# A change to a kernel

A Trainium2 kernel in raw Bass. Each change is traced through the code before it is run; then its result is given, and at the end why.

## The inputs

From the reference program:

~~~python
D_MODEL = 1024
BATCH = 1
SEQ = 256
DEPTH = 2
HEAD_DIM = 64
ROT_DIM = HEAD_DIM // 4
ROPE_THETA = 500000.0
ATTN_SCALE = HEAD_DIM ** -0.5
EPS = 1e-6
NEG_INF = -1e30
MOBA_HEADS = 8
FOX_HEADS = 8
MOBA_BLOCK = 256
MOBA_TOPK = 3
MOBA_Q_CHUNK = 64
FOX_Q_BLOCK = 128
A_W = MOBA_HEADS * HEAD_DIM
B_W = FOX_HEADS * HEAD_DIM
EVEN_COLS = 3 * A_W + 4 * B_W + FOX_HEADS
EVEN_MIX_WIDTH = A_W + B_W
SWA_Q_HEADS = 16
SWA_KV_HEADS = 2
SWA_WINDOW = 128
ODD_COLS = (SWA_Q_HEADS + 2 * SWA_KV_HEADS) * HEAD_DIM
ODD_MIX_WIDTH = SWA_Q_HEADS * HEAD_DIM
PEER_HEADS = 8
PEER_N_KEYS = 128
PEER_N_EXPERTS = PEER_N_KEYS * PEER_N_KEYS
PEER_TOPK = 16
PEER_QUERY_DIM = 128
PEER_TOKEN_CHUNK = 128
N_EVEN = (DEPTH + 1) // 2
N_ODD = DEPTH // 2
kernel_name = "hybrid_moba_fox_swa_peer"
_drawn_inputs = setup_inputs
def setup_inputs(seed: int = 0) -> dict:
    key = jax.random.key(seed)
    ks = jax.random.split(key, 20)
    f32 = jnp.float32
    def nrm(k, shape, scale):
        return jax.random.normal(k, shape, f32) * scale
    def gain(k, shape):
        return 1.0 + 0.05 * jax.random.normal(k, shape, f32)
    return {
        "x": jax.random.normal(ks[0], (BATCH, SEQ, D_MODEL), f32),
        "attn_norm": gain(ks[1], (DEPTH, D_MODEL)),
        "ffn_norm": gain(ks[2], (DEPTH, D_MODEL)),
        "ev_w_in": nrm(ks[3], (N_EVEN, D_MODEL, EVEN_COLS), D_MODEL ** -0.5),
        "ev_forget_bias": 2.0 + 0.1 * jax.random.normal(ks[4], (N_EVEN, FOX_HEADS), f32),
        "ev_q_norm_a": gain(ks[5], (N_EVEN, HEAD_DIM)),
        "ev_k_norm_a": gain(ks[6], (N_EVEN, HEAD_DIM)),
        "ev_q_norm_b": gain(ks[7], (N_EVEN, HEAD_DIM)),
        "ev_k_norm_b": gain(ks[8], (N_EVEN, HEAD_DIM)),
        "ev_w_out": nrm(ks[9], (N_EVEN, EVEN_MIX_WIDTH, D_MODEL), EVEN_MIX_WIDTH ** -0.5),
        "od_w_in": nrm(ks[10], (N_ODD, D_MODEL, ODD_COLS), D_MODEL ** -0.5),
        "od_q_norm": gain(ks[11], (N_ODD, HEAD_DIM)),
        "od_k_norm": gain(ks[12], (N_ODD, HEAD_DIM)),
        "od_sinks": nrm(ks[13], (N_ODD, SWA_Q_HEADS), 0.5),
        "od_w_out": nrm(ks[14], (N_ODD, ODD_MIX_WIDTH, D_MODEL), ODD_MIX_WIDTH ** -0.5),
        "peer_w_query": nrm(ks[15], (DEPTH, D_MODEL, PEER_HEADS * PEER_QUERY_DIM), D_MODEL ** -0.5),
        "peer_sub_keys": nrm(ks[16], (DEPTH, PEER_HEADS, 2, PEER_N_KEYS, PEER_QUERY_DIM // 2),
                             (PEER_QUERY_DIM // 2) ** -0.5),
        "peer_down": nrm(ks[17], (DEPTH, PEER_N_EXPERTS, D_MODEL), D_MODEL ** -0.5),
        "peer_up": nrm(ks[18], (DEPTH, PEER_N_EXPERTS, D_MODEL), 0.25),
    }
def setup_inputs(seed=0):
    import zlib
    import numpy as np
    out = dict(_drawn_inputs(seed))
    spreads = {}
    factors = {'ev_q_norm_a': 2.922,
     'ev_k_norm_a': 2.998,
     'ev_q_norm_b': 3.061,
     'ev_k_norm_b': 3.222,
     'od_q_norm': 4.161,
     'od_k_norm': 4.321,
     'od_sinks': 32.042}
    for name, (base, spread) in spreads.items():
        noise = np.random.default_rng([zlib.crc32(name.encode()), seed]).standard_normal(out[name].shape)
        drawn = base * np.exp(spread * noise) if base else spread * noise
        out[name] = __import__('jax').numpy.asarray(drawn.astype(out[name].dtype))
    for name, factor in factors.items():
        out[name] = (out[name] * factor).astype(out[name].dtype)
    return out
~~~

## The kernel

This version passes the check below. Parts that the changes do not touch are left out, as marked.

~~~python
from contextlib import ExitStack
import concourse.bass as bass
from concourse import mybir
ALU = mybir.AluOpType
ACT = mybir.ActivationFunctionType
F32 = mybir.dt.float32
BF16 = mybir.dt.bfloat16
U32 = mybir.dt.uint32
AX_X = mybir.AxisListType.X
P = 128
D = 1024
KT = D // P
HD = 64
HEADS = 16
EPS = 1e-6
NEG_INF = -1e30
BIG = 3.0e38
SCALE = HD ** -0.5
ROT = 8
CW = 512
PH = 8
TK = 16
NK = 128
EXPERTS = NK * NK
STAGES = [(0, 0), (0, 1), (1, 0), (1, 1)]
RING = 8
DIAGS = RING
WSLOTS = 2
AUGW = HD + 2
C_ID, C_M0, C_TRI, C_ONES, C_M1, C_COS, C_SIN, C_IOTA, C_EPS, C_END = 0, 128, 384, 512, 640, 896, 912, 928, 944, 945
CHUNKS = [[(CW * c, CW) for c in range(7)] + [(7 * CW, 8)], [(0, CW), (CW, CW), (2 * CW, 256)]]
UNITS = PH * TK // RING
AHEAD = 2
PIECE_CHUNKS = [{"proj0": (0, 1), "proj1": (2, 3, 4), "proj2": (5, 6, 7)},
                {"proj0": (0,), "proj1": (1,), "proj2": (2,)}]
FRONT = ["norm", "turn", "proj0", "proj1", "proj2", "heads", "attn0", "attn1", "attn2", "attn3", "out",
         "ffn", "wq0", "wq1", "topk0", "topk1", "topk2", "topk3"]
SIDE = [("proj", 1, c) for c in (6, 2, 5, 0)]
EARLY = SIDE[2:]
def schedule():
    steps = [("front", 0, "norm"), ("front", 0, "turn"), ("chunks", 0, (0,)), ("front", 1, "norm"),
             ("chunks", 0, (1,)), ("front", 1, "turn"), ("chunks", 0, (2, 3, 4, 5, 6, 7))]
    steps += [("front", 0, p) for p in ("heads", "attn", "out", "ffn", "wq0", "wq1", "topk0")]
    steps += [("chunks", 1, (5, 0, 1)), ("first dots",), ("chunks", 1, (3, 4, 7))]
    for s in range(4):
        steps.append(("open", s))
        if s == 0:
            pieces = [[(0, "topk1")], [(0, "topk2")], [(0, "topk3")]]
            pieces += [[(1, p) for p in ps] for ps in [[p] for p in FRONT[5:11]] + [["ffn", "wq0"]] +
                       [[p] for p in FRONT[13:]]]
            ends = [0, 1, 2] + list(range(3, 15))
        elif s < 3:
            pieces = [[(s + 1, p) for p in ps] for ps in [FRONT[0:3], FRONT[3:5]] + [[p] for p in FRONT[5:11]] +
                      [["ffn", "wq0"]] + [[p] for p in FRONT[13:]]]
            ends = list(range(1, 15))
        else:
            pieces, ends = [], []
        at = 0
        for end, ps in zip(ends, pieces):
            if end > at:
                steps.append(("units", s, at, end))
            steps += [("front", f, p) for f, p in ps]
            at = end
        steps += [("units", s, at, UNITS - AHEAD)] * (at < UNITS - AHEAD) + [("close", s)]
    return steps
def companion(s, j):
    return (SIDE[j // KT], j % KT) if s == 0 else (None, None)
def attn_heads(piece):
    return (0, HEADS) if piece == "attn" else (4 * int(piece[4]), 4 * int(piece[4]) + 4)
def head_span(l, c):
    if l == 0:
        return {0: (0, 8, 0), 1: (8, 8, 1), 3: (16, 8, 2), 4: (24, 8, 3)}.get(c)
    return ((0, 8, 0), (8, 8, 0), (16, 2, 1))[c]
def bank_uses():
    mm, tp, chunks = [], [], []
    def take(*uses):
        for use in uses:
            chunks.append(use)
            if use not in SIDE:
                mm.append(use)
    for step in SCHEDULE:
# ... lines 82 to 87 left out
        _, s, piece = step
# ... lines 89 to 91 left out
        elif piece in PIECE_CHUNKS[l]:
# ... lines 93 to 102 left out
        elif piece == "out":
            tp += [("att", s, i) for i in range(2)]
            take(*[("out", s, c) for c in range(2)])
        elif piece == "ffn":
            tp += [("h2", s, i) for i in range(2)]
        elif piece in ("wq0", "wq1"):
            c = int(piece[2])
            take(("wq", s, c))
            tp += [("pq", s, g) for g in (2 * c, 2 * c + 1)]
            mm += [("sc", s, 0)] * (c == 0)
        elif piece in ("topk0", "topk1", "topk2") and (s, piece) != (0, "topk0"):
            mm.append(("sc", s, int(piece[4]) + 1))
    return mm, tp, chunks
SCHEDULE = schedule()
def q_head(layer, j):
    return j if layer == 1 or j < 8 else 16 + j - 8
def k_head(layer, j):
    return 16 + j // 8 if layer == 1 else 8 + j if j < 8 else 24 + j - 8
def k_rows(layer, j):
    return HD if layer == 1 or j < 8 else AUGW
class Banks:
    def __init__(self, full, free, tensors, uses):
        self.full, self.free, self.tensors = full, free, tensors
        self.number = {u: n for n, u in enumerate(uses)}
    def bank(self, use):
        return self.tensors[self.number[use] % 2]
    def freed(self, use):
        return self.free[self.number[use] % 2]
    def wait_room(self, eng, use):
        n = self.number[use]
        if n >= 2:
            eng.wait_ge(self.free[n % 2], n // 2)
    def wait_full(self, eng, use):
        eng.wait_ge(self.full, self.number[use] + 1)
    def wait_evacuated(self, eng, use):
        n = self.number[use]
        eng.wait_ge(self.free[n % 2], n // 2 + 1)
def build(nc, x_in, consts, attn_norm, ffn_norm, w_in0, fbias, head_gains0, w_out0, w_in1,
          head_gains1, sinks, w_out1, w_query, keys_t, down, up, out):
    ctx = ExitStack()
    with ctx:
        def sb(name, shape, dt=F32):
            return ctx.enter_context(nc.sbuf_tensor(name, shape, dt))
        def sem(name):
            return ctx.enter_context(nc.semaphore(name))
# ... lines 148 to 152 left out
        iota = cst[:, C_IOTA:C_IOTA + TK]
# ... lines 154 to 176 left out
        onehot = probs[:, 0, :].rearrange("p (a b) -> p a b", a=TK)
        probs_t = sb("probs_t", [P, 2, 2 * P])
        ids = sb("ids", [P, 4 * PH * TK], U32)
        gates = sb("gates", [P, 4 * PH * TK])
        down_ids = sb("down_ids", [P, 2, RING], U32)
        up_ids = sb("up_ids", [P, 2, RING], U32)
        dots = sb("dots", [P, RING])
# ... lines 184 to 190 left out
        rstd = sb("rstd", [P, 1])
        head_ss = sb("head_ss", [P, 8])
        rope_tmp = raw[:, 0:4 * 18 * ROT].rearrange("p (a h r) -> p a h r", a=4, h=18)
        fz = sb("fz", [P, 2, 4, 8])
        log_f = sb("log_f", [P, 2, 8])
        neg_max = sb("neg_max", [P, HEADS])
        row_sum = sb("row_sum", [P, HEADS])
        sink_e = sb("sink_e", [P, HEADS])
        neg_sink = sb("neg_sink", [P, HEADS])
        top_v = sb("top_v", [P, 4, TK])
        top_i = sb("top_i", [P, 4, TK], U32)
        rest = sb("rest", [P, TK * TK])
        cand = sb("cand", [P, TK * TK])
        best_v = sb("best_v", [P, PH, TK])
        best_i = sb("best_i", [P, TK], U32)
        top_if = sb("top_if", [P, 4, TK])
        half_i = sb("half_i", [P, TK], U32)
        half_f = sb("half_f", [P, TK])
        id_1 = sb("id_1", [P, TK])
        id_2 = sb("id_2", [P, TK])
        g_sum = sb("g_sum", [P, 2])
        def bank(name):
            return ctx.enter_context(nc.psum_tensor(name, [P, CW], F32))
        acc = [bank("acc0"), bank("acc1")]
        mm_banks = [bank("mm0"), bank("mm1")]
        tp_banks = [bank("tp0"), bank("tp1")]
        o_banks = [bank("o0"), bank("o1")]
        consts_in = sem("consts_in")
        x_in_sem = [sem("x_in0"), sem("x_in1")]
        attn_gain_in = sem("attn_gain_in")
# ... lines 221 to 239 left out
        best_ready, gexp_ready, ids_ready = sem("best_ready"), sem("gexp_ready"), sem("ids_ready")
# ... lines 241 to 251 left out
        mm = Banks(mm_full, mm_free, mm_banks, mm_uses)
# ... lines 253 to 256 left out
        def banks_of(use):
            return side if use in SIDE else mm
        def early_rows(i):
            return up_rows[:, 4 * i:4 * i + 4, :].rearrange("p k (b n) -> p (k b) n", n=CW)
        def chunk_cols(use):
            kind, s, c = use
            return CHUNKS[STAGES[s][0]][c] if kind == "proj" else (CW * c, CW)
        def chunk_source(use):
            kind, s, c = use
            l = STAGES[s][0]
            a, w = chunk_cols(use)
            m = {"proj": (w_in0, w_in1), "out": (w_out0, w_out1), "wq": (w_query[0], w_query[1])}[kind][l]
            return m[:, a:a + w].rearrange("(kt p) n -> p kt n", p=P)
        def qk_group(s, g):
            l = STAGES[s][0]
            if g < 4:
                return [(q_head(l, j), j, k_rows(l, j)) for j in range(4 * g, 4 * g + 4)]
            if l == 0:
                return [(k_head(l, j), j, k_rows(l, j)) for j in range(4 * (g - 4), 4 * (g - 4) + 4)]
            return [(16 + i, i, HD) for i in range(2)]
        def v_cols(l, j):
            return slice(HD * j, HD * j + HD) if l == 0 else slice(HD * (j // 8), HD * (j // 8) + HD)
        def wait_residual(eng, s):
            for c in range(2):
                mm.wait_evacuated(eng, ("out", s, c))
        block = ctx.enter_context(nc.Block())
        @block.sync
        def _(sp):
            def layer_loads(l):
                sp.dma_start(gain_ffn[:, :], ffn_norm[l].partition_broadcast(P)).then_inc(norms_in, 16)
                sp.dma_start(keys[:, :, :], keys_t[:, l]).then_inc(keys_in, 16)
            def gain_load(l):
                sp.dma_start(gain_attn[:, :], attn_norm[l].partition_broadcast(P)).then_inc(attn_gain_in, 16)
            sp.dma_start(x[:, 0, :], x_in[0:P, :]).then_inc(x_in_sem[0], 16)
            gain_load(0)
            for n, use in enumerate(slot_list):
                if use == ("proj", 2, 0):
                    sp.wait_ge(h2_ready, 2)
                    mm.wait_full(sp, ("sc", 1, 3))
                    gain_load(1)
                    layer_loads(1)
# ... lines 298 to 313 left out
        def _(pool):
            def gather(table, rows, id_column, k, landed):
                pool.indirect_dma_start(
                    out=rows[:, k, :], out_offset=None, in_=table,
                    in_offset=bass.IndirectOffsetOnAxis(ap=id_column, axis=0)).then_inc(landed[k], 16)
            def slot(n, k, parity, table, rows, ids_now, staged, used, landed):
                if not (isinstance(n, int) and n <= 0):
                    pool.wait_ge(used, RING * n + k + 1 - RING)
                    pool.sem_inc(slots_claimed, 1)
                if k == 0:
                    nc.gpsimd.tensor_copy(ids_now[:, parity, :], ids[:, bass.ds(RING * n, RING)]).then_inc(staged, 1)
                    pool.wait_ge(staged, n + 1)
                    pool.sem_inc(slots_claimed, 1)
                gather(table, rows, ids_now[:, parity, k:k + 1], k, landed)
            def down_slot(n, k, parity):
                slot(n, k, parity, down, down_rows, down_ids, down_staged, dots_done, down_in)
            def up_slot(n, k, parity):
                slot(n, k, parity, up, up_rows, up_ids, up_staged, up_done, up_in)
            def head(g, last=False):
                if not last:
                    pool.wait_ge(ids_ready, g + 2)
                for half in range(2):
                    n = 2 * g + half
                    for k in range(RING):
                        if not last:
                            down_slot(n + AHEAD, k, half)
                        up_slot(n, k, half)
            pool.wait_ge(ids_ready, 1)
            for n in range(AHEAD):
                for k in range(RING):
# ... lines 344 to 350 left out
        def _(act):
            def evacuate(banks, use, dst, src):
                banks.wait_full(act, use)
                nc.scalar.copy(dst, src).then_inc(banks.freed(use), 1)
            def transposed(kind, s, dst=act_t):
                for i in range(2):
                    evacuate(tp, (kind, s, i), dst[:, 4 * i:4 * i + 4, :],
                             tp.bank((kind, s, i))[:, :].rearrange("p (a b) -> p a b", a=4))
            def projection(use):
                _, s, c = use
                l, t = STAGES[s]
                banks = banks_of(use)
                b = banks.bank(use)
                heads_of = b[:, :].rearrange("p (h d) -> p h d", d=HD)
                if l == 1 and c == 2:
                    banks.wait_full(act, use)
                    nc.scalar.copy(v[:, t, 0:P], b[:, P:2 * P])
                    evacuate(banks, use, aug[:, 16:18, 0:HD], heads_of[:, 0:2, :])
                elif head_span(l, c):
                    a, n, _ = head_span(l, c)
                    evacuate(banks, use, aug[:, a:a + n, 0:HD], heads_of)
                elif c in (2, 5):
                    i = c // 5
                    evacuate(banks, use, v[:, t, CW * i:CW * i + CW], b[:, :])
                elif c == 6:
                    banks.wait_full(act, use)
                    nc.scalar.activation(gate[:, t, :], b[:, :], ACT.Exp, scale=-1.0).then_inc(banks.freed(use), 1)
                if head_span(l, c):
                    a, n, _ = head_span(l, c)
                    banks.wait_evacuated(act, use)
                    nc.scalar.activation(squares[:, 0:n, :], aug[:, a:a + n, 0:HD], ACT.Square).then_inc(squares_ready, 1)
                    act.wait_ge(head_ss_ready, norm_no[use] + 1)
                    nc.scalar.activation(head_ss[:, 0:n], head_ss[:, 0:n], ACT.Sqrt, scale=1.0 / HD,
                                         bias=eps).then_inc(head_rms_ready, 1)
            def front(s, piece):
                l, t = STAGES[s]
                nkeys = (t + 1) * P
                if piece == "norm":
# ... lines 389 to 394 left out
                    elif s:
                        act.wait_ge(ids_ready, PH * s)
                    nc.scalar.activation(h_attn, x[:, t, :], ACT.Square, accum_out=sumsq[:, :]).then_inc(ss1_ready, 1)
                    act.wait_ge(ss1_ready, s + 1)
                    nc.scalar.activation(rms[:, :], sumsq[:, :], ACT.Sqrt, scale=1.0 / D, bias=eps).then_inc(rms1_ready, 1)
                elif piece == "turn":
                    if s >= 2:
# ... lines 402 to 406 left out
                elif piece == "heads":
                    if s == 1:
                        act.wait_ge(ids_ready, PH)
                    if l == 0:
                        act.wait_ge(fz_ready, s + 1)
                        nc.scalar.activation(fz[:, t, 2, :], fz[:, t, 1, :], ACT.Exp).then_inc(fe_ready, 1)
                        act.wait_ge(fe_ready, s + 1)
                        nc.scalar.activation(fz[:, t, 3, :], fz[:, t, 2, :], ACT.Ln, bias=1.0).then_inc(fln_ready, 1)
                    for g in range(8 if l == 0 else 5):
                        heads = qk_group(s, g)
# ... lines 417 to 422 left out
                elif piece.startswith("attn"):
                    first, end = attn_heads(piece)
                    def transposed_probs(j):
                        if j >= 2 or s:
                            act.wait_ge(pv_done, HEADS * s + j - 1)
                        evacuate(tp, ("PT", s, j), probs_t[:, j % 2, 0:nkeys], tp.bank(("PT", s, j))[:, 0:nkeys])
                        use, k = companion(s, j)
                        if k == KT - 1:
                            projection(use)
                    for j in range(first, end):
                        mm.wait_evacuated(act, ("S", s, j))
                        nc.scalar.activation(probs[:, j % 2, 0:nkeys], probs[:, j % 2, 0:nkeys], ACT.Exp,
                                             scale=-1.0, bias=neg_max[:, j:j + 1],
                                             accum_out=row_sum[:, j:j + 1]).then_inc(probs_ready, 1)
                        if j > first:
                            transposed_probs(j - 1)
                        if l == 1 and j % 8 == 7:
                            i = j // 8
                            act.wait_ge(sink_in_ready, 2 * t + i + 1)
                            nc.scalar.activation(sink_e[:, 8 * i:8 * i + 8], sink_e[:, 8 * i:8 * i + 8],
                                                 ACT.Exp).then_inc(sink_e_ready, 1)
                    transposed_probs(end - 1)
                elif piece == "out":
                    mm.wait_full(act, ("proj", s, len(CHUNKS[l]) - 1))
                    transposed("att", s)
                elif piece == "ffn":
                    wait_residual(act, s)
                    nc.scalar.activation(queries, x[:, t, :], ACT.Square, accum_out=sumsq[:, :]).then_inc(ss2_ready, 1)
                    act.wait_ge(ss2_ready, s + 1)
                    nc.scalar.activation(rms[:, :], sumsq[:, :], ACT.Sqrt, scale=1.0 / D, bias=eps).then_inc(rms2_ready, 1)
                    mm.wait_full(act, ("out", s, 1))
                    transposed("h2", s)
                elif piece in ("wq0", "wq1"):
                    c = int(piece[2])
                    evacuate(mm, ("wq", s, c), queries[:, CW * c:CW * c + CW], mm.bank(("wq", s, c))[:, :])
                    for g in (2 * c, 2 * c + 1):
                        evacuate(tp, ("pq", s, g), q_t[0:HD, 4 * g:4 * g + 4, :],
                                 tp.bank(("pq", s, g))[0:HD, :].rearrange("p (a b) -> p a b", a=4))
                elif piece.startswith("topk"):
                    b = int(piece[4])
                    pair = best_v[:, 2 * b:2 * b + 2, :]
                    act.wait_ge(best_ready, 4 * s + b + 1)
                    nc.scalar.activation(pair, pair, ACT.Exp).then_inc(gexp_ready, 1)
            def gelu(u):
                act.wait_ge(dots_done, RING * (u + 1))
                nc.scalar.activation(gelus[:, :], dots[:, :], ACT.Gelu).then_inc(gelu_done, 1)
            def unit(u, with_down=True):
                act.wait_ge(w_ready, u + 1)
                if not (isinstance(u, int) and u == 0):
                    act.wait_ge(diag_ready, RING * u)
                nc.scalar.copy(w_now[:, :], gates[:, bass.ds(RING * u, RING)]).then_inc(w_taken, 1)
                act.wait_ge(w_taken, u + 1)
                for k in range(RING):
                    if not (isinstance(u, int) and RING * u + k + 1 - DIAGS <= 0):
                        act.wait_ge(up_done, RING * u + k + 1 - DIAGS)
                    nc.scalar.activation(diags[:, k, :], ident, ACT.Copy, scale=w_now[:, k:k + 1]).then_inc(diag_ready, 1)
                if with_down:
                    gelu(u + AHEAD)
# ... lines 481 to 483 left out
            act.dma_start(sink[:, :], sinks.partition_broadcast(P)).then_inc(small_in, 16)
            act.dma_start(f_bias[:, :], fbias.partition_broadcast(P)).then_inc(small_in, 16)
            act.wait_ge(consts_in, 16)
            for step in SCHEDULE:
                if step[0] == "front":
                    front(*step[1:])
                elif step[0] == "chunks":
                    for c in step[2]:
                        projection(("proj", step[1], c))
                elif step[0] == "first dots":
                    for u in range(AHEAD):
                        gelu(u)
                elif step[0] == "units":
                    s, a, b = step[1:]
                    a, b = UNITS * s + a, UNITS * s + b
                    if a == 0:
                        unit(0)
                        a = 1
                    if b - a > 1:
                        with act.Fori(a, b) as u:
                            unit(u)
                    elif b > a:
                        unit(a)
                elif step[0] == "close":
                    s = step[1]
                    for u in range(UNITS * (s + 1) - AHEAD, UNITS * (s + 1)):
                        unit(u, with_down=s < 3)
                    act.wait_ge(up_done, PH * TK * (s + 1))
                    for c in range(2):
                        nc.scalar.copy(x[:, STAGES[s][1], CW * c:CW * c + CW], acc[c][:, :]).then_inc(x_out_ready, 1)
        @block.tensor
        def _(pe):
            def transposes(kind, s, src):
                for i in range(2):
                    use = (kind, s, i)
                    tp.wait_room(pe, use)
                    for k in range(4):
                        last = nc.tensor.transpose(tp.bank(use)[:, k * P:(k + 1) * P],
                                                   src[:, (4 * i + k) * P:(4 * i + k + 1) * P], ident)
                    last.then_inc(tp_full, 1)
            def project(use, tiles=range(KT)):
# ... lines 525 to 539 left out
                if k == KT - 1:
                    last.then_inc(banks.full, 1)
            def key_scores(s, g):
                use = ("sc", s, g)
                tp.wait_evacuated(pe, ("pq", s, g))
                mm.wait_room(pe, use)
                for i in range(4):
                    last = nc.tensor.matmul(mm.bank(use)[:, i * NK:(i + 1) * NK], q_t[0:HD, 4 * g + i, :],
                                            keys[:, 4 * g + i, :], start=True, stop=True)
                last.then_inc(mm_full, 1)
            def front(s, piece):
# ... lines 551 to 580 left out
                    def scores(j):
                        use = ("S", s, j)
                        rows = k_rows(l, j)
                        mm.wait_room(pe, use)
                        kj = j if l == 0 else j // 8
                        nc.tensor.matmul(mm.bank(use)[:, 0:nkeys], q_t[0:rows, j, :], k_t[0:rows, kj, 0:nkeys],
                                         start=True, stop=True).then_inc(mm_full, 1)
                    def values(j):
                        use = ("PT", s, j)
                        tp.wait_evacuated(pe, use)
                        if j % 8 == 0 and s:
                            pe.wait_ge(o_free, 2 * (s - 1) + j // 8 + 1)
                        o = o_banks[j // 8][:, (j % 8) * HD:(j % 8 + 1) * HD]
                        for i in range(t + 1):
                            last = nc.tensor.matmul(o, probs_t[:, j % 2, i * P:(i + 1) * P], v[:, i, v_cols(l, j)],
                                                    start=(i == 0), stop=(i == t))
                        last.then_inc(pv_done, 1)
# ... lines 598 to 629 left out
                elif piece in ("wq0", "wq1"):
# ... lines 631 to 633 left out
                    for g in (2 * c, 2 * c + 1):
                        use = ("pq", s, g)
                        tp.wait_room(pe, use)
                        for i in range(4):
                            last = nc.tensor.transpose(tp.bank(use)[0:HD, i * P:(i + 1) * P],
                                                       queries[:, (4 * g + i) * HD:(4 * g + i + 1) * HD], ident)
                        last.then_inc(tp_full, 1)
                    if c == 0:
                        pe.wait_ge(keys_in, 16 * (l + 1))
                        key_scores(s, 0)
                elif piece in ("topk0", "topk1", "topk2") and (s, piece) != (0, "topk0"):
                    key_scores(s, int(piece[4]) + 1)
            def residual(s):
                wait_residual(pe, s)
                if s:
                    pe.wait_ge(x_out_ready, 2 * s)
                else:
                    for use in EARLY:
                        side.wait_evacuated(pe, use)
                for c in range(2):
                    nc.tensor.matmul(acc[c][:, :], ident, x[:, STAGES[s][1], CW * c:CW * c + CW], start=True, stop=False,
                                     skip_group_check=True)
            def unit(u, last=False):
                for k in range(RING):
                    pe.wait_ge(diag_ready, RING * u + k + 1)
                    pe.wait_ge(up_in[k], 16 * (u + 1))
                    for c in range(2):
                        ins = nc.tensor.matmul(acc[c][:, :], diags[:, k, :], up_rows[:, k, CW * c:CW * c + CW],
                                               start=False, stop=(last and k == RING - 1), skip_group_check=True)
                    ins.then_inc(up_done, 1)
# ... lines 664 to 687 left out
        def _(dve):
            steps = [0]
            def tick(ins):
                steps[0] += 1
                return ins.then_inc(dve_step, 1)
            def settle():
                dve.wait_ge(dve_step, steps[0])
            def link(ins):
                tick(ins)
                settle()
            def norm(x_t, gain, dst):
                link(nc.vector.reciprocal(rstd[:, :], rms[:, :]))
                return nc.vector.scalar_tensor_tensor(dst, x_t, rstd[:, 0:1], gain[:, :], ALU.mult, ALU.mult)
            def top16(values, place_v, place_i, scratch):
                link(nc.vector.max(place_v[:, 0:8], values))
                tick(nc.vector.max_index(place_i[:, 0:8], place_v[:, 0:8], values))
                link(nc.vector.match_replace(scratch, place_v[:, 0:8], values, -BIG))
                link(nc.vector.max(place_v[:, 8:16], scratch))
                return nc.vector.max_index(place_i[:, 8:16], place_v[:, 8:16], scratch)
            def projection(use):
                _, s, c = use
                l = STAGES[s][0]
                if head_span(l, c):
                    a, n, gain = head_span(l, c)
                    dve.wait_ge(squares_ready, norm_no[use] + 1)
                    nc.vector.tensor_reduce(head_ss[:, 0:n], squares[:, 0:n, :], AX_X, ALU.add).then_inc(head_ss_ready, 1)
                    dve.wait_ge(head_rms_ready, norm_no[use] + 1)
                    link(nc.vector.reciprocal(head_ss[:, 0:n], head_ss[:, 0:n]))
                    heads = aug[:, a:a + n, 0:HD]
                    link(nc.vector.tensor_tensor(heads, heads, head_ss[:, 0:n].unsqueeze(2).to_broadcast([P, n, HD]), ALU.mult))
                    link(nc.vector.tensor_tensor(heads, heads, g_heads[l][:, gain:gain + 1, :].to_broadcast([P, n, HD]), ALU.mult))
                if (l, c) != (0, 7):
                    return
                mm.wait_full(dve, use)
                nc.vector.tensor_tensor(fz[:, STAGES[s][1], 0, :], mm.bank(use)[:, 0:8], f_bias[:, :],
                                        ALU.add).then_inc(mm.freed(use), 1)
                mm.wait_evacuated(dve, use)
            def front(s, piece):
                l, t = STAGES[s]
                nkeys = (t + 1) * P
                if piece == "norm":
                    dve.wait_ge(rms1_ready, s + 1)
                    dve.wait_ge(attn_gain_in, 16 * (l + 1))
                    norm(x[:, t, :], gain_attn, h_attn).then_inc(h1_ready, 1)
                    if s == 0:
                        dve.wait_ge(small_in, 4 * 16)
                        for g in (g_heads[0][:, 0, :], g_heads[0][:, 2, :], g_heads[1][:, 0, :]):
                            link(nc.vector.tensor_scalar(g, g, SCALE, None, ALU.mult))
# ... lines 736 to 739 left out
                elif piece == "heads":
# ... lines 741 to 754 left out
                    if l == 0:
                        dve.wait_ge(fln_ready, s + 1)
                        nc.vector.tensor_tensor(log_f[:, t, :], fz[:, t, 0, :], fz[:, t, 3, :], ALU.subtract).then_inc(log_f_ready, 1)
                        use = ("F", s)
                        mm.wait_full(dve, use)
                        f = mm.bank(use)[:, 0:8].unsqueeze(2)
                        nc.vector.tensor_copy(aug[:, 16:24, HD:HD + 1], f)
                        last = nc.vector.tensor_scalar(aug[:, 24:32, HD + 1:HD + 2], f, -1.0, None, ALU.mult)
                        last.then_inc(mm.freed(use), 1)
                        nc.vector.memset(aug[:, 16:24, HD + 1:HD + 2], 1.0)
                        last = nc.vector.memset(aug[:, 24:32, HD:HD + 1], 1.0)
                    last.then_inc(aug_ready, 1)
                    if l == 0:
                        banks_of(("proj", s, 6)).wait_evacuated(dve, ("proj", s, 6))
                        link(nc.vector.tensor_scalar(gate[:, t, :], gate[:, t, :], 1.0, None, ALU.add))
                        link(nc.vector.reciprocal(gate[:, t, :], gate[:, t, :]))
                elif piece.startswith("attn"):
                    first, end = attn_heads(piece)
                    mask = masks[l][:, 2 * P - nkeys:2 * P]
                    for j in range(first, end):
                        use = ("S", s, j)
                        mm.wait_full(dve, use)
                        if j >= 2:
                            tp.wait_full(dve, ("PT", s, j - 2))
                        nc.vector.tensor_tensor_reduce(
                            out=probs[:, j % 2, 0:nkeys], in0=mm.bank(use)[:, 0:nkeys], in1=mask, scale=-1.0,
                            scalar=neg_sink[:, j:j + 1] if l == 1 else BIG, op0=ALU.add, op1=ALU.min,
                            accum_out=neg_max[:, j:j + 1]).then_inc(mm.freed(use), 1)
                        if j % 8 == 7:
                            i = j // 8
                            heads = slice(8 * i, 8 * i + 8)
                            if l == 1:
                                for i2 in (j - 1, j):
                                    mm.wait_evacuated(dve, ("S", s, i2))
                                nc.vector.tensor_tensor(sink_e[:, heads], sink[:, heads], neg_max[:, heads],
                                                        ALU.add).then_inc(sink_in_ready, 1)
                                dve.wait_ge(sink_e_ready, 2 * t + i + 1)
                                dve.wait_ge(probs_ready, HEADS * s + j + 1)
                                link(nc.vector.tensor_tensor(row_sum[:, heads], row_sum[:, heads], sink_e[:, heads], ALU.add))
                            dve.wait_ge(probs_ready, HEADS * s + j + 1)
                            link(nc.vector.reciprocal(row_sum[:, heads], row_sum[:, heads]))
                elif piece == "out":
                    for i in range(2):
                        dve.wait_ge(pv_done, HEADS * s + 8 * (i + 1))
                        heads = slice(8 * i, 8 * i + 8)
                        o = attended[:, CW * i:CW * i + CW].rearrange("p (h d) -> p h d", d=HD)
# ... lines 801 to 804 left out
                    if l == 0:
                        dve.wait_ge(o_free, 2 * s + 2)
                        nc.vector.tensor_tensor(attended[:, CW:2 * CW], attended[:, CW:2 * CW], gate[:, t, :],
                                                ALU.mult).then_inc(gated, 1)
                    for c in range(2):
                        use = ("out", s, c)
                        mm.wait_full(dve, use)
                        xc = x[:, t, CW * c:CW * c + CW]
                        nc.vector.tensor_tensor(xc, xc, mm.bank(use)[:, :], ALU.add).then_inc(mm.freed(use), 1)
                elif piece == "ffn":
                    dve.wait_ge(rms2_ready, s + 1)
                    dve.wait_ge(norms_in, 16 * (l + 1))
                    norm(x[:, t, :], gain_ffn, h_ffn[:, s % 2, :]).then_inc(h2_ready, 1)
                elif piece.startswith("topk"):
                    b = int(piece[4])
                    use = ("sc", s, b)
                    mm.wait_full(dve, use)
                    pair = best_v[:, 2 * b:2 * b + 2, :]
                    at = PH * TK * s + 2 * TK * b
                    for h in range(2):
                        for i in (2 * h, 2 * h + 1):
                            last = top16(mm.bank(use)[:, i * NK:(i + 1) * NK], top_v[:, i, :], top_i[:, i, :], rest[:, 0:NK])
                            if i < 3:
                                tick(last)
                            else:
                                last.then_inc(mm.freed(use), 1)
                                mm.wait_evacuated(dve, use)
                        settle()
                        tick(nc.vector.tensor_copy(top_if[:, 2 * h:2 * h + 2, :], top_i[:, 2 * h:2 * h + 2, :]))
                        link(nc.vector.tensor_tensor(
                            cand[:, :].rearrange("p (a b) -> p a b", a=TK),
                            top_v[:, 2 * h, :].unsqueeze(2).to_broadcast([P, TK, TK]),
                            top_v[:, 2 * h + 1, :].unsqueeze(1).to_broadcast([P, TK, TK]), ALU.add))
                        link(top16(cand[:, :], best_v[:, 2 * b + h, :], best_i[:, :], rest[:, :]))
                        if h == 1:
                            link(nc.vector.tensor_copy(g_sum[:, :].unsqueeze(2), pair[:, :, 0:1]))
                            nc.vector.tensor_tensor(pair, pair, g_sum[:, :].unsqueeze(2).to_broadcast([P, 2, TK]),
                                                    ALU.subtract).then_inc(best_ready, 1)
                        for half, (dst, op, by) in enumerate(((id_1, ALU.logical_shift_right, 4), (id_2, ALU.bitwise_and, 15))):
                            link(nc.vector.tensor_single_scalar(half_i[:, :], best_i[:, :], by, op))
                            link(nc.vector.tensor_copy(half_f[:, :], half_i[:, :]))
                            link(nc.vector.tensor_tensor(onehot, half_f[:, :].unsqueeze(2).to_broadcast([P, TK, TK]),
                                                         iota.unsqueeze(1).to_broadcast([P, TK, TK]), ALU.is_equal))
                            names = top_if[:, 2 * h + half, :].unsqueeze(1).to_broadcast([P, TK, TK])
                            link(nc.vector.tensor_tensor(onehot, onehot, names, ALU.mult))
                            link(nc.vector.tensor_reduce(dst[:, :], onehot, AX_X, ALU.add))
                        link(nc.vector.tensor_scalar(id_1[:, :], id_1[:, :], float(NK), float(l * EXPERTS), ALU.mult, ALU.add))
                        link(nc.vector.tensor_tensor(id_1[:, :], id_1[:, :], id_2[:, :], ALU.add))
                        nc.vector.tensor_copy(ids[:, at + TK * h:at + TK * (h + 1)], id_1[:, :]).then_inc(ids_ready, 1)
                    dve.wait_ge(gexp_ready, 4 * s + b + 1)
                    link(nc.vector.tensor_reduce(g_sum[:, :], pair, AX_X, ALU.add))
                    link(nc.vector.reciprocal(g_sum[:, :], g_sum[:, :]))
                    link(nc.vector.tensor_tensor(
                        gates[:, at:at + 2 * TK].rearrange("p (a b) -> p a b", a=2), pair,
                        g_sum[:, :].unsqueeze(2).to_broadcast([P, 2, TK]), ALU.mult))
            def unit(u, s):
                for k in range(RING):
                    dve.wait_ge(down_in[k], 16 * (u + 1))
                    nc.vector.scalar_tensor_tensor(
                        down_rows[:, k, :], down_rows[:, k, :], 1.0, h_ffn[:, s % 2, :], ALU.mult, ALU.mult,
                        accum_out=dots[:, k:k + 1]).then_inc(dots_done, 1)
                dve.wait_ge(gelu_done, u + 1)
                now = gates[:, bass.ds(RING * u, RING)]
                nc.vector.tensor_tensor(now, gelus[:, :], now, ALU.mult).then_inc(w_ready, 1)
            dve.wait_ge(consts_in, 16)
            for step in SCHEDULE:
                if step[0] == "front":
                    front(*step[1:])
                elif step[0] == "chunks":
                    for c in step[2]:
                        projection(("proj", step[1], c))
                elif step[0] == "first dots":
                    for u in range(AHEAD):
                        unit(u, 0)
                elif step[0] == "units":
                    s, a, b = step[1:]
                    a, b = UNITS * s + a + AHEAD, UNITS * s + b + AHEAD
                    if b - a > 1:
                        with dve.Fori(a, b) as u:
                            unit(u, s)
                    else:
                        unit(a, s)
                elif step[0] == "close" and step[1] < 3:
                    for u in range(AHEAD):
                        unit(UNITS * (step[1] + 1) + u, step[1] + 1)
def kernel(x, attn_norm, ffn_norm, ev_w_in, ev_forget_bias, ev_q_norm_a, ev_k_norm_a,
# ... lines 891 to 924 left out
    args = [nc.dram_tensor(k, v.shape, mybir.dt.from_np(v.dtype), kind="ExternalInput").ap() for k, v in arrays.items()]
    args.append(nc.dram_tensor("out", (2 * P, D), F32, kind="ExternalOutput").ap())
# ... lines 927 to 930 left out
~~~

## The check

Each version is built for the chip and then run in the instruction-level simulator with its race detector on. The run must end, and the outputs must be finite and agree with the reference within bounds. A version can fail by a data race, a semaphore race, a deadlock, NaN or inf, wrong values, a read of memory that it has not written, or a refusal by the build. The simulator fills memory that was never written with NaN and refuses most reads of bytes that still belong to an earlier tile. The race detector takes semaphore waits and drains, with what follows from them, as order. Queue order serves between TensorE's matmuls and transposes, except in the row-tile case below; on another engine it does not order a compute instruction's write after an earlier compute instruction's read, whatever the distance. It also counts as data races, when nothing orders them, two engines on one PSUM bank and 32-partition quadrant, reads included; two matmuls from different row tiles of one tiling mode into one bank and quadrant; and two Pool instructions in which different Q7 cores both read or both write the same 16 partitions, the cores being counted from each operand's start partition. A wait on an engine's compute instruction covers its earlier compute instructions. Most reads of SBUF or PSUM bytes last written under another tensor's name are refused, padding included.

## Change 1, to the kernel above

~~~diff
--- before.py
+++ after.py
@@ -34,37 +34,41 @@
 PIECE_CHUNKS = [{"proj0": (0, 1), "proj1": (2, 3, 4), "proj2": (5, 6, 7)},
                 {"proj0": (0,), "proj1": (1,), "proj2": (2,)}]
 FRONT = ["norm", "turn", "proj0", "proj1", "proj2", "heads", "attn0", "attn1", "attn2", "attn3", "out",
-         "ffn", "wq0", "wq1", "topk0", "topk1", "topk2", "topk3"]
+         "ffn", "wq0", "wq1"] + [f"topk{h}" for h in range(8)]
 SIDE = [("proj", 1, c) for c in (6, 2, 5, 0)]
 EARLY = SIDE[2:]
 def schedule():
     steps = [("front", 0, "norm"), ("front", 0, "turn"), ("chunks", 0, (0,)), ("front", 1, "norm"),
              ("chunks", 0, (1,)), ("front", 1, "turn"), ("chunks", 0, (2, 3, 4, 5, 6, 7))]
-    steps += [("front", 0, p) for p in ("heads", "attn", "out", "ffn", "wq0", "wq1", "topk0")]
-    steps += [("chunks", 1, (5, 0, 1)), ("first dots",), ("chunks", 1, (3, 4, 7))]
+    steps += [("front", 0, p) for p in ("heads", "attn", "out", "ffn", "wq0", "wq1", "topk0", "topk1")]
+    steps += [("dots", 0), ("chunks", 1, (5, 0)), ("dots", 1), ("chunks", 1, (1, 3, 4, 7))]
     for s in range(4):
         steps.append(("open", s))
         if s == 0:
-            pieces = [[(0, "topk1")], [(0, "topk2")], [(0, "topk3")]]
-            pieces += [[(1, p) for p in ps] for ps in [[p] for p in FRONT[5:11]] + [["ffn", "wq0"]] +
-                       [[p] for p in FRONT[13:]]]
-            ends = [0, 1, 2] + list(range(3, 15))
+            pieces = ["topk3", "topk4 topk5", "topk6", "topk7"]
+            own = len(pieces)
+            pieces += ["heads", "attn0 attn1", "attn2 attn3 out", "ffn wq0 wq1"]
+            pieces += ["topk0", "topk1", "topk2", "topk3", "topk4", "topk5 topk6", "topk7"]
+            steps.append(("front", 0, "topk2"))
+            pieces = [[(int(i >= own), p) for p in ps.split()] for i, ps in enumerate(pieces)]
         elif s < 3:
-            pieces = [[(s + 1, p) for p in ps] for ps in [FRONT[0:3], FRONT[3:5]] + [[p] for p in FRONT[5:11]] +
-                      [["ffn", "wq0"]] + [[p] for p in FRONT[13:]]]
-            ends = list(range(1, 15))
+            pieces = ["norm turn proj0", "proj1 proj2", "heads attn0", "attn1 attn2 attn3", "out", "ffn wq0 wq1",
+                      "topk0", "topk1", "topk2", "topk3", "topk4", "topk5", "topk6", "topk7"]
+            pieces = [[(s + 1, p) for p in ps.split()] for ps in pieces]
         else:
-            pieces, ends = [], []
+            pieces = []
+        pieces = pieces[:UNITS - AHEAD]
         at = 0
-        for end, ps in zip(ends, pieces):
-            if end > at:
-                steps.append(("units", s, at, end))
+        for end, ps in enumerate(pieces, 1):
+            steps.append(("units", s, at, end))
             steps += [("front", f, p) for f, p in ps]
             at = end
         steps += [("units", s, at, UNITS - AHEAD)] * (at < UNITS - AHEAD) + [("close", s)]
     return steps
 def companion(s, j):
     return (SIDE[j // KT], j % KT) if s == 0 else (None, None)
+def next_scores(s, piece):
+    return {"topk0": 1 if s else None, "topk2": 2, "topk4": 3}.get(piece)
 def attn_heads(piece):
     return (0, HEADS) if piece == "attn" else (4 * int(piece[4]), 4 * int(piece[4]) + 4)
 def head_span(l, c):
@@ -110,8 +114,8 @@
             take(("wq", s, c))
             tp += [("pq", s, g) for g in (2 * c, 2 * c + 1)]
             mm += [("sc", s, 0)] * (c == 0)
-        elif piece in ("topk0", "topk1", "topk2") and (s, piece) != (0, "topk0"):
-            mm.append(("sc", s, int(piece[4]) + 1))
+        elif next_scores(s, piece):
+            mm.append(("sc", s, next_scores(s, piece)))
     return mm, tp, chunks
 SCHEDULE = schedule()
 def q_head(layer, j):
@@ -197,18 +201,19 @@
         row_sum = sb("row_sum", [P, HEADS])
         sink_e = sb("sink_e", [P, HEADS])
         neg_sink = sb("neg_sink", [P, HEADS])
-        top_v = sb("top_v", [P, 4, TK])
-        top_i = sb("top_i", [P, 4, TK], U32)
+        top_v = sb("top_v", [P, 2, TK])
+        top_i = sb("top_i", [P, 2, TK], U32)
         rest = sb("rest", [P, TK * TK])
         cand = sb("cand", [P, TK * TK])
-        best_v = sb("best_v", [P, PH, TK])
+        best_v = sb("best_v", [P, TK])
+        neg_best = sb("neg_best", [P, 1])
         best_i = sb("best_i", [P, TK], U32)
-        top_if = sb("top_if", [P, 4, TK])
+        top_if = sb("top_if", [P, 2, TK])
         half_i = sb("half_i", [P, TK], U32)
         half_f = sb("half_f", [P, TK])
         id_1 = sb("id_1", [P, TK])
         id_2 = sb("id_2", [P, TK])
-        g_sum = sb("g_sum", [P, 2])
+        g_sum = sb("g_sum", [P, 1])
         def bank(name):
             return ctx.enter_context(nc.psum_tensor(name, [P, CW], F32))
         acc = [bank("acc0"), bank("acc1")]
@@ -459,10 +464,9 @@
                         evacuate(tp, ("pq", s, g), q_t[0:HD, 4 * g:4 * g + 4, :],
                                  tp.bank(("pq", s, g))[0:HD, :].rearrange("p (a b) -> p a b", a=4))
                 elif piece.startswith("topk"):
-                    b = int(piece[4])
-                    pair = best_v[:, 2 * b:2 * b + 2, :]
-                    act.wait_ge(best_ready, 4 * s + b + 1)
-                    nc.scalar.activation(pair, pair, ACT.Exp).then_inc(gexp_ready, 1)
+                    act.wait_ge(best_ready, PH * s + int(piece[4]) + 1)
+                    nc.scalar.activation(best_v[:, :], best_v[:, :], ACT.Exp, bias=neg_best[:, :],
+                                         accum_out=g_sum[:, :]).then_inc(gexp_ready, 1)
             def gelu(u):
                 act.wait_ge(dots_done, RING * (u + 1))
                 nc.scalar.activation(gelus[:, :], dots[:, :], ACT.Gelu).then_inc(gelu_done, 1)
@@ -490,9 +494,8 @@
                 elif step[0] == "chunks":
                     for c in step[2]:
                         projection(("proj", step[1], c))
-                elif step[0] == "first dots":
-                    for u in range(AHEAD):
-                        gelu(u)
+                elif step[0] == "dots":
+                    gelu(step[1])
                 elif step[0] == "units":
                     s, a, b = step[1:]
                     a, b = UNITS * s + a, UNITS * s + b
@@ -641,8 +644,8 @@
                     if c == 0:
                         pe.wait_ge(keys_in, 16 * (l + 1))
                         key_scores(s, 0)
-                elif piece in ("topk0", "topk1", "topk2") and (s, piece) != (0, "topk0"):
-                    key_scores(s, int(piece[4]) + 1)
+                elif next_scores(s, piece):
+                    key_scores(s, next_scores(s, piece))
             def residual(s):
                 wait_residual(pe, s)
                 if s:
@@ -816,47 +819,40 @@
                     dve.wait_ge(norms_in, 16 * (l + 1))
                     norm(x[:, t, :], gain_ffn, h_ffn[:, s % 2, :]).then_inc(h2_ready, 1)
                 elif piece.startswith("topk"):
-                    b = int(piece[4])
-                    use = ("sc", s, b)
+                    h = int(piece[4])
+                    use = ("sc", s, h // 2)
                     mm.wait_full(dve, use)
-                    pair = best_v[:, 2 * b:2 * b + 2, :]
-                    at = PH * TK * s + 2 * TK * b
-                    for h in range(2):
-                        for i in (2 * h, 2 * h + 1):
-                            last = top16(mm.bank(use)[:, i * NK:(i + 1) * NK], top_v[:, i, :], top_i[:, i, :], rest[:, 0:NK])
-                            if i < 3:
-                                tick(last)
-                            else:
-                                last.then_inc(mm.freed(use), 1)
-                                mm.wait_evacuated(dve, use)
-                        settle()
-                        tick(nc.vector.tensor_copy(top_if[:, 2 * h:2 * h + 2, :], top_i[:, 2 * h:2 * h + 2, :]))
-                        link(nc.vector.tensor_tensor(
-                            cand[:, :].rearrange("p (a b) -> p a b", a=TK),
-                            top_v[:, 2 * h, :].unsqueeze(2).to_broadcast([P, TK, TK]),
-                            top_v[:, 2 * h + 1, :].unsqueeze(1).to_broadcast([P, TK, TK]), ALU.add))
-                        link(top16(cand[:, :], best_v[:, 2 * b + h, :], best_i[:, :], rest[:, :]))
-                        if h == 1:
-                            link(nc.vector.tensor_copy(g_sum[:, :].unsqueeze(2), pair[:, :, 0:1]))
-                            nc.vector.tensor_tensor(pair, pair, g_sum[:, :].unsqueeze(2).to_broadcast([P, 2, TK]),
-                                                    ALU.subtract).then_inc(best_ready, 1)
-                        for half, (dst, op, by) in enumerate(((id_1, ALU.logical_shift_right, 4), (id_2, ALU.bitwise_and, 15))):
-                            link(nc.vector.tensor_single_scalar(half_i[:, :], best_i[:, :], by, op))
-                            link(nc.vector.tensor_copy(half_f[:, :], half_i[:, :]))
-                            link(nc.vector.tensor_tensor(onehot, half_f[:, :].unsqueeze(2).to_broadcast([P, TK, TK]),
-                                                         iota.unsqueeze(1).to_broadcast([P, TK, TK]), ALU.is_equal))
-                            names = top_if[:, 2 * h + half, :].unsqueeze(1).to_broadcast([P, TK, TK])
-                            link(nc.vector.tensor_tensor(onehot, onehot, names, ALU.mult))
-                            link(nc.vector.tensor_reduce(dst[:, :], onehot, AX_X, ALU.add))
-                        link(nc.vector.tensor_scalar(id_1[:, :], id_1[:, :], float(NK), float(l * EXPERTS), ALU.mult, ALU.add))
-                        link(nc.vector.tensor_tensor(id_1[:, :], id_1[:, :], id_2[:, :], ALU.add))
-                        nc.vector.tensor_copy(ids[:, at + TK * h:at + TK * (h + 1)], id_1[:, :]).then_inc(ids_ready, 1)
-                    dve.wait_ge(gexp_ready, 4 * s + b + 1)
-                    link(nc.vector.tensor_reduce(g_sum[:, :], pair, AX_X, ALU.add))
+                    for i in range(2):
+                        first = (2 * (h % 2) + i) * NK
+                        last = top16(mm.bank(use)[:, first:first + NK], top_v[:, i, :], top_i[:, i, :], rest[:, 0:NK])
+                        if h % 2 and i:
+                            last.then_inc(mm.freed(use), 1)
+                            mm.wait_evacuated(dve, use)
+                        else:
+                            tick(last)
+                    settle()
+                    tick(nc.vector.tensor_copy(top_if[:, :, :], top_i[:, :, :]))
+                    link(nc.vector.tensor_tensor(
+                        cand[:, :].rearrange("p (a b) -> p a b", a=TK),
+                        top_v[:, 0, :].unsqueeze(2).to_broadcast([P, TK, TK]),
+                        top_v[:, 1, :].unsqueeze(1).to_broadcast([P, TK, TK]), ALU.add))
+                    link(top16(cand[:, :], best_v[:, :], best_i[:, :], rest[:, :]))
+                    nc.vector.tensor_scalar(neg_best[:, :], best_v[:, 0:1], -1.0, None, ALU.mult).then_inc(best_ready, 1)
+                    for half, (dst, op, by) in enumerate(((id_1, ALU.logical_shift_right, 4), (id_2, ALU.bitwise_and, 15))):
+                        link(nc.vector.tensor_single_scalar(half_i[:, :], best_i[:, :], by, op))
+                        link(nc.vector.tensor_copy(half_f[:, :], half_i[:, :]))
+                        link(nc.vector.tensor_tensor(onehot, half_f[:, :].unsqueeze(2).to_broadcast([P, TK, TK]),
+                                                     iota.unsqueeze(1).to_broadcast([P, TK, TK]), ALU.is_equal))
+                        names = top_if[:, half, :].unsqueeze(1).to_broadcast([P, TK, TK])
+                        link(nc.vector.tensor_tensor(onehot, onehot, names, ALU.mult))
+                        link(nc.vector.tensor_reduce(dst[:, :], onehot, AX_X, ALU.add))
+                    link(nc.vector.tensor_scalar(id_1[:, :], id_1[:, :], float(NK), float(l * EXPERTS), ALU.mult, ALU.add))
+                    link(nc.vector.tensor_tensor(id_1[:, :], id_1[:, :], id_2[:, :], ALU.add))
+                    at = TK * (PH * s + h)
+                    nc.vector.tensor_copy(ids[:, at:at + TK], id_1[:, :]).then_inc(ids_ready, 1)
+                    dve.wait_ge(gexp_ready, PH * s + h + 1)
                     link(nc.vector.reciprocal(g_sum[:, :], g_sum[:, :]))
-                    link(nc.vector.tensor_tensor(
-                        gates[:, at:at + 2 * TK].rearrange("p (a b) -> p a b", a=2), pair,
-                        g_sum[:, :].unsqueeze(2).to_broadcast([P, 2, TK]), ALU.mult))
+                    link(nc.vector.tensor_scalar(gates[:, at:at + TK], best_v[:, :], g_sum[:, 0:1], None, ALU.mult))
             def unit(u, s):
                 for k in range(RING):
                     dve.wait_ge(down_in[k], 16 * (u + 1))
@@ -873,9 +869,8 @@
                 elif step[0] == "chunks":
                     for c in step[2]:
                         projection(("proj", step[1], c))
-                elif step[0] == "first dots":
-                    for u in range(AHEAD):
-                        unit(u, 0)
+                elif step[0] == "dots":
+                    unit(step[1], 0)
                 elif step[0] == "units":
                     s, a, b = step[1:]
                     a, b = UNITS * s + a + AHEAD, UNITS * s + b + AHEAD
~~~

### Trace

1. Hunks in order.
- `FRONT` gains `topk4`..`topk7`; PIECE_CHUNKS is untouched.
- `schedule`: stage 0's prelude runs topk0 and topk1; the step "first dots" becomes `("dots", 0)` and `("dots", 1)` around the chunks (5, 0); the piece lists are rewritten and cut by `pieces = pieces[:UNITS - AHEAD]`.
- `next_scores` replaces the key-score condition in `bank_uses` and on PE; this touches mm bank numbering.
- Buffers: `top_v`, `top_i` and `top_if` become [P, 2, TK], `best_v` [P, TK], `g_sum` [P, 1]; `neg_best` [P, 1] is new.
- ACT topk: one Exp per head with bias `neg_best` and accumulator `g_sum`; `best_ready` and `gexp_ready` now count PH per stage.
- ACT and DVE handle `"dots"`.
- DVE topk works one head per piece; `mm.freed` is incremented only for an odd head; `ids_ready` counts one per head as before.

2. The piece counts. UNITS = 8·16/8 = 16 and AHEAD = 2, so the cut keeps 14 entries. Stages 1 and 2 list `"norm turn proj0"`, `"proj1 proj2"`, `"heads attn0"`, `"attn1 attn2 attn3"`, `"out"`, `"ffn wq0 wq1"`, which is 6, plus topk0..topk7, which is 8: 14, nothing cut. Stage 0 lists 4 own entries, then `"heads"`, `"attn0 attn1"`, `"attn2 attn3 out"`, `"ffn wq0 wq1"`, which is 4, then `"topk0"`, `"topk1"`, `"topk2"`, `"topk3"`, `"topk4"`, `"topk5 topk6"`, `"topk7"`, which is 7. The sum is 15. The slice keeps indices 0 to 13 and drops index 14, which is `[(1, "topk7")]`. No later line adds that piece: stage 1's list holds only front 2. So front 1 never runs topk7 on any engine.

3. What goes missing with it? On DVE, `if h % 2 and i:` with h = 7 is the only increment of `mm.freed(("sc", 1, 3))`; topk6 (h = 6) merely ticks. Also missing are the 16th `ids_ready`, the 16th `best_ready` and `gexp_ready`, and the columns of `ids` and `gates` for head 15, that is 16·15 = 240 to 255. After stage 0, `ids_ready` is 8 + 7 = 15.

4. Does the build object? `bank_uses` walks the same SCHEDULE; `next_scores(1, "topk4")` returns 3, so ("sc", 1, 3) still has a number and SP's `mm.wait_full(sp, ("sc", 1, 3))` finds it. PE still writes it at topk4. Nothing printed refuses the cut.

5. PE after stage 0. The printed tail of the mm list has ("sc", 1, 3) as use n. Front 2 has l = 1, whose pieces take chunk 0, then chunk 1, then chunk 2: ("proj", 2, 0) is n + 1 and ("proj", 2, 1) is n + 2, since neither is in SIDE. `wait_room` for n + 2 asks `free[n % 2] >= (n + 2)//2`, that is n//2 + 1. Exactly the uses of that parity up to n must have freed; ("sc", 1, 3) has not, so the count stops at n//2. `project` is partly left out, but a wait for room there can never be met.

6. Could a later increment meet it? Uses of that parity after n are written by the same PE queue after this point, so their evacuations cannot come earlier. The engine queue is in order for its waits. The stall is permanent.

7. ACT may stop sooner. In norm the branch `elif s: act.wait_ge(ids_ready, PH * s)` asks 16 for s = 2, with 15 available; the preceding branch condition is left out, so whether s = 2 takes this one is not visible. If it does, ACT sits before `ss1_ready`, hence before `rms1_ready`, and DVE sits at `dve.wait_ge(rms1_ready, s + 1)`. DVE is the engine that would add the 16th id at front 2's topk0, which lies later. That is a closed cycle too.

8. Could the missing ids be gathered first, giving a read of unwritten memory? Pool's `head(g)` waits `ids_ready >= g + 2`; unit 30 is reached by g = 14, which needs 16. Only front 2's topk0 could lift the count to 16, and it comes after "proj1 proj2", `heads` and attention of front 2, which need the bank of step 5. So Pool waits and never reads columns 240 to 255.

9. Remaining places up to that point. Prelude: `dots 0` needs ids head 0, and Pool's `ids_ready, 1` is met by topk0. Pool's head(0) waits 2, met by topk1. DVE unit(0) waits `gelu_done` 1, and ACT's matching `gelu(0)` sits at the same step. In stage 0, `units(0, 0, 1)` runs dots unit 2 (head 1); unit 0's up rows come in head(0). Unit 4's dots follow topk3 to topk5; close's units 16 and 17 use head 8, written by front 1's topk0. These all close.

10. Where ("sc", 0, 1) is taken lies in omitted lines: `next_scores(0, "topk0")` is None, as the old condition also was. Whether those lines name "first dots" cannot be seen; the finding does not rest on it.

11. Who writes the new operands? `neg_best` is written by DVE after `link(top16(...))` settles `best_v`, and its `best_ready` increment precedes ACT's read. ACT's Exp overwrites `best_v` and writes `g_sum`; DVE waits `gexp_ready` before its reciprocal. The next head's first write to `best_v` follows that wait, and ACT's next `g_sum` write follows a later `best_ready`, after the linked reads. The pointer bias and accumulator output are ordinary ScalarE operands.

12. Is scratch ordered? Between i = 0 and i = 1, the ticked `max_index` reading `rest` is covered by the settle in the next `link(max)`, ahead of `match_replace`. For an odd head `mm.wait_evacuated` covers the final `max_index`; then `settle()` covers ticked ones. `top_if` copies 2 rows of both, matching `names` index `half` 0 and 1. No race here.

13. Weighing. The certain fault is the fifteenth piece cut by the slice of 14: ("sc", 1, 3) is never freed and `ids_ready` stops at 15, so stage 1's front 2 stalls on every schedule. Wrong ids or unwritten gates would rank behind, because Pool cannot pass its wait. The forecast is a deadlock at front 2's projection, or already at its norm.

Verdict before the run: it deadlocks (chance of passing: 3 in 100).

### Result

The version deadlocked.

~~~text
DeadlockException: Deadlock detected!
simulate(): machine quiescent with 9 timeline(s) still parked — deadlock:
  Core 0: DVE waits for ACT, ACT waits for DVE.
  The program has branches, so an instruction said to be still to come may never run.
  Core 0: DVE is stuck at I-7275 (EventSemaphore, just before kernel.py:702): rms1_ready (Sem122) is 2 and must be >= 3. ACT I-1472 (Activation, kernel.py:404) would add 1, but comes 2 instructions after I-1470, where ACT is stuck; 1 more instruction would add to it.
  Core 0: ACT is stuck at I-1470 (Activation, kernel.py:402): ids_ready (Sem144) is 15 and must be >= 16. DVE I-7555 (TensorCopy, kernel.py:852) would add 1, but comes 174 instructions after I-7275, where DVE is stuck; 15 more instructions would add to it.
  Core 0: PE is stuck at I-3942 (EventSemaphore, just before kernel.py:524): h1_ready (Sem123) is 2 and must be >= 3. DVE I-7278 (TensorScalarPtr, kernel.py:703) would add 1, but comes 2 instructions after I-7275, where DVE is stuck; 1 more instruction would add to it.
  Core 0: SP is stuck at I-111 (DMACopy, kernel.py:307): mm_full (Sem111) is 62 and must be >= 63. PE I-3963 (Matmult, kernel.py:541) would add 1, but comes 18 instructions after I-3942, where PE is stuck; 53 more instructions would add to it.
  Core 0: PL is stuck at I-387 (EventSema
~~~

## Trying a fix

Steps 2, 3 and 7 found it: stage 0 lists 15 pieces, and `pieces[:UNITS - AHEAD]` cuts `topk7`. ACT's line shows `ids_ready` at 15, needing 16; DVE's shows `rms1_ready` at 2, needing 3. A repair must place all heads within 14 pieces.

~~~diff
--- before.py
+++ after.py
@@ -49,5 +49,5 @@
             own = len(pieces)
             pieces += ["heads", "attn0 attn1", "attn2 attn3 out", "ffn wq0 wq1"]
-            pieces += ["topk0", "topk1", "topk2", "topk3", "topk4", "topk5 topk6", "topk7"]
+            pieces += ["topk0", "topk1", "topk2", "topk3", "topk4", "topk5 topk6 topk7"]
             steps.append(("front", 0, "topk2"))
             pieces = [[(int(i >= own), p) for p in ps.split()] for i, ps in enumerate(pieces)]
~~~

Stage 0 now has 4 + 4 + 6 = 14 pieces, so the slice drops none. Head 7 of front 1 frees ("sc", 1, 3) and brings `ids_ready` to 16 before front 2. Earlier pieces keep their places, and the bank order is unchanged because `topk7` takes no bank. The remaining risk is a second fault in fronts 2 and 3, which the run never reached; their lists already count 14, and the printed waits close. Chance of passing: 85 in 100.

The patched version passed the check.

The pass confirms that `topk7` now runs and that the later fronts finish; the patched version was not run on a chip. The patch cures the fault: `topk7` of front 1 now follows `topk6` with no unit between them, and the list still takes 14 units. Joining front 0's `"topk6", "topk7"` would also give 14. "must place all heads within 14 pieces" is too strong: `topk2` runs outside the list. "which the run never reached" is false for front 2: ACT stood in its norm.

## Why change 1 failed

The rule comes from the code: `schedule` cuts each stage's list to UNITS − AHEAD entries, while `act.wait_ge(ids_ready, PH * s)` counts on every head of the stages before s. The wait also stands in the starting kernel, where stage 0 had 15 pieces too; its `ends` began with 0, so `topk1` ran without a unit of its own and nothing was cut. A chip would hang as well: the printed semaphore counts are program arithmetic, and the Trainium skill's page "Debugging Trainium Hangs" names unsatisfiable waits as a cause.

The trace in hindsight. Step 2 decided it, and the recounts in steps 3 and 8, of `ids_ready`, of the lost columns and of Pool's need, hold.

Step 7 rested on a left-out branch condition; the message settles it in favour of that step. Step 5's stall for room in the bank of ("sc", 1, 3) also follows from the cut, but PE stopped earlier, at `h1_ready`, so that stall was not reached; it leaned on the partly hidden `project` and `bank_uses`. The patched version runs `topk7` and does not have it.

To carry over. When a change regroups a hand-written schedule and cuts its list to a fixed length, count the entries of every stage against the cut, and follow each dropped piece to the semaphore counts that later stages wait for.
